# A change to a kernel

A Trainium2 kernel in raw Bass. Each change is traced through the code before it is run; then its result is given, and at the end why.

## The inputs

From the reference program:

~~~python
D_MODEL = 1024
BATCH = 1
SEQ = 256
DEPTH = 2
N_A_LAYERS = DEPTH // 2
N_B_LAYERS = DEPTH - N_A_LAYERS
PLE_DIM = 256
DN_ALPHA = (2.0 * DEPTH) ** 0.25
DN_BETA = (8.0 * DEPTH) ** -0.25
NORM_EPS = 1e-5
ML_HEADS = 8
ML_QK_DIM = D_MODEL // (2 * ML_HEADS)
ML_V_DIM = D_MODEL // ML_HEADS
ML_CHUNK = 64
ML_Q_END = ML_HEADS * ML_QK_DIM
ML_K_END = 2 * ML_HEADS * ML_QK_DIM
ML_V_END = ML_K_END + ML_HEADS * ML_V_DIM
ML_I_END = ML_V_END + ML_HEADS
ML_F_END = ML_I_END + ML_HEADS
ML_IN_COLS = ML_F_END + D_MODEL
MLA_HEADS = 8
MLA_NOPE_DIM = 128
MLA_ROPE_DIM = 64
MLA_V_DIM = 128
MLA_KV_RANK = 256
MLA_Q_RANK = 384
ROPE_THETA = 10000.0
ATTN_BLOCK = 128
PEER_HEADS = 8
PEER_N_KEYS = 128
PEER_N_EXPERTS = PEER_N_KEYS * PEER_N_KEYS
PEER_KEY_DIM = 256
PEER_HALF = PEER_KEY_DIM // 2
PEER_TOPK = 16
PEER_BLOCK = 128
DEPTH_2 = 1
RET_HEADS = 4
RET_QK_DIM = 128
RET_V_DIM = 256
RET_CHUNK = 128
RET_QK_W = RET_HEADS * RET_QK_DIM
RET_V_W = RET_HEADS * RET_V_DIM
def setup_inputs(seed=0):
    out = dict(first_inputs(seed))
    for name, value in second_inputs(seed + 1).items():
        if name != "x":
            out[name + "_2"] = value
    return out
def setup_inputs(seed=0):
    import zlib
    import numpy as np
    out = dict(_drawn_inputs(seed))
    spreads = {}
    factors = {'kv_norm_g': 4.924, 'b_q_norm_g': 6.532, 'na_rel_bias_2': 8.0, 'ffn2_post_norm_2': 3.654}
    for name, (base, spread) in spreads.items():
        noise = np.random.default_rng([zlib.crc32(name.encode()), seed]).standard_normal(out[name].shape)
        drawn = base * np.exp(spread * noise) if base else spread * noise
        out[name] = __import__('jax').numpy.asarray(drawn.astype(out[name].dtype))
    for name, factor in factors.items():
        out[name] = (out[name] * factor).astype(out[name].dtype)
    return out
~~~

## The kernel

This version passes the check below. Parts that the changes do not touch are left out, as marked.

~~~python
from contextlib import ExitStack
import numpy as np
import concourse.bass as bass
from concourse import mybir
P = 128
D = 1024
T = 256
TB = T // P
KC = D // P
RING = 4
BODY = 8
F32 = mybir.dt.float32
# ... lines 13 to 30 left out
H8 = 8
# ... lines 32 to 39 left out
GROUP = 4
# ... lines 41 to 44 left out
RET_H = 4
# ... lines 46 to 50 left out
STREAM = (
# ... lines 52 to 56 left out
    + [("rqk", 8), ("rv", 8), ("rg", 8), ("nqk", 8), ("nv", 4), ("g_ret", 8), ("g_na", 8)]
    + [("na_out", 4), ("ret_out", 8), ("mix_out", 8)]
    + [("ffn2_in", 2 * FF_TILES), ("ffn2_out", FF_TILES)]
)
ACC_ORDER = ["a_v", "a_og", "a_out", "v0", "ple_gate0", "kv_q_down", "uq_rope", "up_v", "b_out",
             "v1", "ple_gate1", "ffn1_out", "rqk", "rv", "rg", "nv", "g_ret", "g_na",
             "na_out", "ret_out", "mix_out", "ffn2_out"]
TURN_ORDER = ["ml_out", "ln0_0", "ln0_1", "ln1_0", "ln1_1", "x2", "rqk", "ret"]
# ... lines 65 to 86 left out
        out += [((name, "probs", h), 1)]
    return out + [((name, "out", H8 - 1), 1)]
def peer_slots(layer):
    return [(f"wq{layer}", 16), (f"scores{layer}", 8), (f"u{layer}", EXPERT_TILES + GROUPS),
            (f"ple_proj{layer}", 4)]
def u_slot(layer, j):
    return SLOT[f"u{layer}"] + j + min(max(j - FIRST_GROUP, 0), GROUPS)
def group_slot(layer, n):
    return u_slot(layer, FIRST_GROUP + n) + 1
def tiles_with_gates(layer, j):
    return (EXPERT_TILES - FIRST_GROUP - 1) * layer + j - FIRST_GROUP
def gated_before(j):
    return GROUP * min(max(j - FIRST_GROUP, 0), GROUPS)
def turn(name):
    return [(f"turn_{name}", 4)]
SLOT_ORDER = (
    [("gates", 1), ("a_qk", 8), ("gate_cols", 1)]
    + attention_order("ml", ["decay", "scores"], ["out"])
    + turn("ml_out") + turn("ln0_0") + peer_slots(0) + turn("ln0_1") + turn("x1")
    + [("latents", 3), ("up_k", 8), ("uq_nope", 8), ("rope", 2)]
    + attention_order("mla", ["scores"], ["probs", "out"])
    + turn("ln1_0") + peer_slots(1) + turn("ln1_1")
    + turn("rms1") + [("ffn1", 2 * FF_TILES)] + turn("rms2") + [("nqk", 8)] + turn("rqk")
    + spaced_order("na") + attention_order("ret", ["scores"], ["out"])
    + turn("ret") + turn("merged") + turn("rms3") + [("ffn2", 2 * FF_TILES)]
# ... lines 112 to 118 stand in the diff
TURNED_STAGES = ("a_out", "wq0", "ple_gate0", "kv_q_down", "wq1", "ple_gate1", "ffn1_in", "rqk", "ret_out", "mix_out",
                 "ffn2_in")
def low_on_pool(name, j):
    if name in TURNED_STAGES:
        return j == 0
    return name in ("u0", "u1") and (j < FIRST_GROUP or (j < FIRST_GROUP + GROUPS and j % 2 == 1))
def low_counts():
    out, done = [], [0, 0]
    for name, n in STREAM:
        for j in range(n if name in SPLIT_STAGES else 0):
            k = int(low_on_pool(name, j))
            done[k] += 1
            out.append((k, done[k]))
    return out
LOW = low_counts()
SLOT = starts(SLOT_ORDER)
SECOND = starts([(name, n - (FIRST_GROUP if name in ("u0", "u1") else 0)) for name, n in STREAM
                 if name in ("wq0", "u0", "wq1", "u1", "ffn1_in", "nqk", "ffn2_in")])
ACC = {name: n for n, name in enumerate(ACC_ORDER)}
TURN = {name: n for n, name in enumerate(TURN_ORDER)}
DIAG = {name: n for n, name in enumerate(DIAG_TURNS)}
ROW_SETS = [2, 2, 2, 2, 1, 1, 1]
def program(nc, a, out):
    with ExitStack() as ctx:
        def sbuf(name, shape, dt=F32):
            return ctx.enter_context(nc.sbuf_tensor(name, shape, dt))
        def sem(name):
            return ctx.enter_context(nc.semaphore(name))
        ps = ctx.enter_context(nc.psum_tensor("ps", [P, 8, 512], F32))
        ring = sbuf("ring", [P, RING, D])
        big_at = nc.sbuf_base
        big = sbuf("big", [P, EXPERT_TILES * T])
# ... lines 151 to 172 left out
        def buf(at, *shape):
            return shaped(big[:, at:at + int(np.prod(shape))], *shape)
        BK = 2048
# ... lines 176 to 178 left out
        def bank(s):
            return ps[:, 4 + s % 4, :]
# ... lines 181 to 195 left out
        TIf = shaped(ps[:, 1, :], TB, 2 * H8, TOPK)
        firsts = shaped(ps[:, 2, :], TB, 2 * H8, TOPK)
        FI = shaped(SC[:, 2048:2304].bitcast(U32), TB, H8, TOPK)
        halves = [SC[:, 2304 + k * T:2304 + (k + 1) * T].bitcast(U32) for k in range(2)]
        HL = shaped(ps[:, 0, :], 2, TB, H8, TOPK)
        FV = shaped(SC[:, 3328:3584], TB, H8, TOPK)
        route_index = [shaped(tops[:, k * T:(k + 1) * T], TB, H8, TOPK) for k in range(2)]
        def expert_rows(j, turns):
            at = turns * (BODY * T) + j * T
            return big[:, at:at + T] if isinstance(turns, int) else big[:, ds(at, T)]
        tiles_hi = sem("tiles_hi")
        tiles_low = [sem("tiles_low_dve"), sem("tiles_low_pool")]
        seconds_here = sem("seconds_here")
        gates_activated = sem("gates_activated")
        gelus_done = sem("gelus_done")
        diag_ready = sem("diag_ready")
        mean_ready = sem("mean_ready")
        sigmoids_here = sem("sigmoids_here")
        products_here = sem("products_here")
        first_summed = sem("first_summed")
        first_centred = sem("first_centred")
        first_scaled = sem("first_scaled")
        staged_hi = sem("staged_hi")
        staged = sem("staged")
# ... lines 220 to 225 stand in the diff
        tiles_begun = sem("tiles_begun")
        slot_full = [sem(f"slot_full{i}") for i in range(4)]
        slot_moved = [sem(f"slot_moved{i}") for i in range(4)]
        acc_full = sem("acc_full")
        acc_moved = sem("acc_moved")
        turn_ready = sem("turn_ready")
        act_step = sem("act_step")
        dve_step = sem("dve_step")
        pool_step = sem("pool_step")
        sqrt_wanted = sem("sqrt_wanted")
        sqrt_done = sem("sqrt_done")
        xt_in = sem("xt_in")
        x_in = sem("x_in")
        gate_w_in = sem("gate_w_in")
        consts_in = sem("consts_in")
        rows_in = sem("rows_in")
        rows_used = sem("rows_used")
        x_rows = sem("x_rows")
        p_in = sem("p_in")
        rope_in = sem("rope_in")
        mix_in = sem("mix_in")
        na_bias_in = sem("na_bias_in")
        zeros_set = sem("zeros_set")
        eps_set = sem("eps_set")
# ... lines 250 to 295 left out
        def take_high(act, name, j, turns=0):
            i = TILE[name] + j
            tile_here(act, i, turns * (BODY // RING))
            part_free(act, i, turns)
            nc.scalar.copy(part(w_hi, i)[:, used(name)], tile(i)[:, used(name)]).then_inc(tiles_hi, 1)
# ... lines 301 to 303 left out
        def take_low(eng, name, j, turns=0):
            i, n = TILE[name] + j, SPLIT[name] + j
            eng.wait_ge(tiles_hi, turns * BODY + n + 1)
            at = used(name)
            eng.tensor_tensor(part(w_lo, i)[:, at], tile(i)[:, at], part(w_hi, i)[:, at], ALU.subtract
                              ).then_inc(tiles_low[LOW[n][0]], 1)
# ... lines 310 to 319 left out
        def free(ins, s):
            return ins.then_inc(slot_moved[s % 4], 1)
        def acc_here(eng, name, tb=TB - 1):
# ... lines 323 to 328 left out
        def head_rows(h):
            return slice(64 * (h % 2), 64 * (h % 2) + 64)
# ... lines 331 to 376 left out
        act_hi = nc.alloc_sbuf_tensor_at("act_hi", [P, FF_TILES, T], F32R, offset=big_at)
        act_lo = nc.alloc_sbuf_tensor_at("act_lo", [P, FF_TILES, T], F32R, offset=big_at + 9 * BK * 4)
        act_f = buf(3 * BK + 1024, T)
        silu_g = buf(3 * BK, 4, T)
        gate_sum = buf(3 * BK + 1280, T)
        up_sum = buf(3 * BK + 1536, T)
        na_bias = buf(5 * BK, TB, H8, 4, 64)
        post_tmp = buf(7 * BK, TB, D)
        rqk = buf(0, TB, 2 * RET_H, 2, 64)
        rqk_rot = buf(BK, TB, 2 * RET_H, 2, 64)
        rqkT = buf(2 * BK, 2 * RET_H, T)
        ret_v = buf(3 * BK, TB, D)
        ret_g = buf(4 * BK, TB, D)
        na_qk = buf(7 * BK, KC, T)
        na_v = buf(8 * BK, TB, 512)
        ret_cos = buf(8 * BK + 1024, TB, 64)
        ret_sin = buf(8 * BK + 1152, TB, 64)
        na_colmask = buf(8 * BK + 1280, 64)
        ret_logit = buf(8 * BK + 1344, 2 * RET_H)
        ret_lg = buf(8 * BK + 1352, 4, 2 * RET_H)
        sig_ret = buf(9 * BK, TB, D)
        sig_na = buf(10 * BK, TB, D)
        ret_y = buf(11 * BK, TB, RET_H, 256)
        ret_d = buf(12 * BK, 2, 512)
# ... lines 401 to 407 stand in the diff
        ret_junk = buf(13 * BK, 256)
        merged = buf(0, TB, D)
        merged_tmp = buf(BK, TB, D)
        GAIN_ML, GAIN_KV, GAIN_Q, GAIN_FFN1, GAIN_MIX, GAIN_FFN2 = 0, 8, 10, 13, 21, 29
        CONSTS = [(ident[:], "ident"), (iota[:], "iota"), (ml_sel[0:H8], "ml_sel"), (ml_mask, "ml_mask"),
                  (cols[:], "cols")]
        CONST_LOADS = len(CONSTS)
        block = ctx.enter_context(nc.Block())
        @block.sync
        def _(sp):
            def load(name, w, j):
                i = TILE[name] + j
                if i >= RING:
                    before = TILE_NAMES[i - RING]
                    if before in SPLIT_STAGES:
                        low_here(sp, SPLIT[before] + i - RING - TILE[before])
                    else:
                        sp.wait_ge(tiles_begun, i - RING + 2)
                sp.dma_start(tile(i)[:, 0:w.shape[2]], w[j]).then_inc(tile_landed[i % RING], 16)
            def stream(name, w):
                n, j = w.shape[0], 0
                if n >= 3 * BODY:
                    for j in range(BODY):
                        load(name, w, j)
# ... lines 432 to 450 left out
        def _(pool):
# ... lines 452 to 465 left out
            def experts(layer):
                name = f"u{layer}"
                for j in range(BODY):
                    take_low(pool, name, j)
                with pool.Fori(1, LOOPED_U // BODY, 1) as turns:
                    for j in range(BODY):
                        take_low(pool, name, j, turns)
                for j in range(LOOPED_U, EXPERT_TILES):
                    if low_on_pool(name, j):
                        take_low(pool, name, j)
# ... lines 476 to 480 left out
                    if 0 <= n < GROUPS:
# ... lines 482 to 484 left out
                        nc.gpsimd.tensor_tensor(distance[:, n % 2], iota[:, None, :].to_broadcast([P, GROUP, P]),
                                                of[:, :, None].to_broadcast([P, GROUP, P]), ALU.subtract
# ... lines 487 to 503 left out
            take_low(pool, "a_out", 0)
            for layer in range(LAYERS):
                take_low(pool, f"wq{layer}", 0)
# ... lines 507 to 509 left out
                take_low(pool, f"ple_gate{layer}", 0)
                scale_first(f"ln{layer}_1")
                load_rows(2 * layer + 2)
                take_low(pool, AFTER_PEER[layer], 0)
# ... lines 514 to 525 left out
            take_low(pool, "rqk", 0)
            load_rows(5)
            take_low(pool, "ret_out", 0)
            take_low(pool, "mix_out", 0)
            sum_first("merged", merged, merged_tmp)
            take_low(pool, "ffn2_in", 0)
            load_rows(6)
        @block.tensor
        def _(pe):
            def begins_tile(mm):
                mm.then_inc(tiles_begun, 1)
            def to_acc(name, lhs, n, width=D):
                halves = [(f, min(512, width - 512 * f)) for f in range((width + 511) // 512)]
                for k in range(n):
                    i = TILE[name] + k
                    tile_here(pe, i)
                    for tb in range(TB):
                        if k == 0:
                            acc_free(pe, name, tb)
                        for f, cnt in halves:
                            mm = nc.tensor.matmul(acc[:, 2 * tb + f, 0:cnt], lhs(k, tb),
                                                  tile(i)[:, 512 * f:512 * f + cnt],
                                                  start=(k == 0), stop=(k == n - 1))
                            if tb == f == 0:
                                begins_tile(mm)
                mm.then_inc(acc_full, TB)
# ... lines 552 to 607 left out
            def split_wide(name, j, xs, k, first, last, turns=0, width=D, per_tile=1):
                halves = [(f, min(512, width - 512 * f)) for f in range((width + 511) // 512)]
                i = TILE[name] + j
                hi_here(name, j, turns)
                for tbs in ((0,), (1,)) if first or last else ((0, 1),):
                    if first:
                        acc_free(pe, name, tbs[0])
                    for n, (x, w) in enumerate(((xs[0], w_hi), (xs[1], w_hi), (xs[0], w_lo))):
                        if w is w_lo:
                            lo_here(name, j, turns)
                        for c in range(per_tile):
                            for tb in tbs:
                                for f, cnt in halves:
                                    at = c * width + 512 * f
                                    mm = nc.tensor.matmul(acc[:, 2 * tb + f, 0:cnt],
                                                          x[:, k + c, tb * P:(tb + 1) * P],
                                                          part(w, i)[:, at:at + cnt],
                                                          start=(first and n == 0 and c == 0),
                                                          stop=(last and n == 2 and c == per_tile - 1))
                                    if n == c == tb == f == 0:
                                        begins_tile(mm)
                    if last:
                        mm.then_inc(acc_full, 1)
            def split_to_acc(name, width=D, per_tile=1, turn=None):
                for k in range(0, KC, per_tile):
                    if turn and k % 2 == 0:
                        moved(pe, SLOT[f"turn_{turn}"] + k // 2)
                    split_wide(name, k // per_tile, (x_hi, x_lo), k, k == 0, k == KC - per_tile,
# ... lines 636 to 715 left out
            def tokens(src):
                return lambda k, tb: src[:, k, tb * P:(tb + 1) * P]
# ... lines 718 to 741 left out
            def ml_first(h):
# ... lines 743 to 748 left out
                r, q, k = head_rows(h), h // 2, 4 + h // 2
# ... lines 750 to 756 left out
            for h in range(H8):
                split_wide("a_og", h, (x_hi, x_lo), h, h == 0, h == H8 - 1)
# ... lines 759 to 773 left out
            def peer(layer):
# ... lines 775 to 833 left out
                def down(j, turns=0):
                    pe.wait_ge(staged, turns * BODY + (EXPERT_TILES * layer + j + 1))
                    split_wide(f"v{layer}", j, (x_hi, x_lo), j % BODY, j == 0, j == EXPERT_TILES - 1, turns)
# ... lines 837 to 875 left out
            to_acc("uq_rope", lambda k, tb: latT[:, 2 + k, tb * P:(tb + 1) * P], 3, width=512)
            up("up_k", 0, 2)
            to_acc("up_v", lambda k, tb: latT[:, k, tb * P:(tb + 1) * P], 2)
# ... lines 879 to 888 left out
            def mla_scores(h):
                s = SLOT[("mla", "scores", h)]
                slot_free(pe, s)
                r = head_rows(h)
# ... lines 893 to 910 left out
            def b_out_of(h):
                moved(pe, SLOT[("mla", "out", h)])
                split_wide("b_out", h, (x_hi, x_lo), h, h == 0, h == H8 - 1)
# ... lines 914 to 934 left out
            def ffn(n, turn):
# ... lines 936 to 944 left out
                for j in range(FF_TILES):
                    pe.wait_ge(inner_step, 3 * (FF_TILES * (n - 1) + j + 1))
                    split_wide(f"ffn{n}_out", j, (act_hi, act_lo), j, j == 0, j == FF_TILES - 1)
# ... lines 948 to 950 left out
            split_to_acc("rqk", turn="rms2")
            split_to_acc("rv")
            split_to_acc("rg")
            for j in range(8):
                split_twin("nqk", j, SLOT["nqk"] + j)
            turn_over("rqk", rqk_rot.rearrange("p t h a b -> p t (h a b)"))
            split_to_acc("nv", width=512, per_tile=2)
            def na_scores(h):
                s = SLOT[("na", "scores", h)]
                slot_free(pe, s)
                r = head_rows(h)
# ... lines 962 to 965 left out
            def na_out(h):
                moved(pe, SLOT[("na", "probs", h)])
                s = SLOT[("na", "out", h)]
                slot_free(pe, s)
                for m in range(TB):
                    mm = nc.tensor.matmul(bank(s)[head_rows(h), 0:T], na_v[:, m, h * 64:(h + 1) * 64],
                                          na_pT[:, h % 2, m * T:(m + 1) * T], start=(m == 0), stop=(m == 1))
                full(mm, s)
            moved(pe, SLOT["nqk"], 8)
            acc_gone(pe, "nv")
            na_scores(0)
            for h in range(H8):
                if h + 1 < H8:
                    na_scores(h + 1)
                if h:
                    na_out(h - 1)
                split_wide("g_ret", h, (x_hi, x_lo), h, h == 0, h == KC - 1)
                pe.wait_ge(probs_ready, H8 + h + 1)
                s = SLOT[("na", "probs", h)]
# ... lines 985 to 989 left out
                full(mm, s)
            na_out(H8 - 1)
            def ret_scores(h):
                s = SLOT[("ret", "scores", h)]
                slot_free(pe, s)
                for m in range(TB):
                    mm = nc.tensor.matmul(bank(s)[:, m * T:(m + 1) * T], rqkT[:, RET_H + h, m * P:(m + 1) * P],
                                          rqkT[:, h, :], start=True, stop=True)
                full(mm, s)
            moved(pe, SLOT["turn_rqk"], 4)
            acc_gone(pe, "rv")
            ret_scores(0)
            for h in range(RET_H):
                split_wide("g_na", 2 * h, (x_hi, x_lo), 2 * h, h == 0, False)
                if h + 1 < RET_H:
                    ret_scores(h + 1)
                split_wide("g_na", 2 * h + 1, (x_hi, x_lo), 2 * h + 1, False, h == RET_H - 1)
                moved(pe, SLOT[("ret", "scores", h)])
                s = SLOT[("ret", "out", h)]
                slot_free(pe, s)
                for tb in range(TB):
                    for m in range(TB):
                        at = m * T + tb * P
                        mm = nc.tensor.matmul(bank(s)[:, tb * T:(tb + 1) * T], ret_p[:, h % 2, at:at + P],
# ... lines 1014 to 1020 stand in the diff
            turn_sum("merged", merged, merged_tmp)
            split_to_acc("mix_out", turn="merged")
            turn_scaled("rms3")
            ffn(2, "rms3")
        @block.scalar
        def _(act):
            step = Steps(act, act_step)
            sqrts = [0]
            S = nc.scalar
            def sqrt_table():
                S.activation(spare[:], ident[:, 0:1], ACT.Sqrt)
            def square_roots(n, at=0):
                sqrts[0] += 1
                act.wait_ge(sqrt_wanted, sqrts[0])
                S.activation(col[:, 1, at:at + n], col[:, 0, at:at + n], ACT.Sqrt).then_inc(sqrt_done, 1)
            def sigmoid_table():
                S.activation(spare[:], ident[:, 0:1], ACT.Sigmoid)
            def rms_root(src, at):
                step.wait()
                step(S.activation(sq_junk, src, ACT.Square, accum_out=col[:, 2, at:at + 1]))
                step.wait()
                S.activation(col[:, 1, at:at + 1], col[:, 2, at:at + 1], ACT.Sqrt, scale=1.0 / D, bias=eps[:]
                             ).then_inc(sqrt_done, 1)
            def roots_by_block(name):
# ... lines 1045 to 1050 left out
            def turned(name, dst, gain=None):
                for q in range(2):
                    s = SLOT[f"turn_{name}"] + q
                    slot_here(act, s)
                    if gain is None:
                        free(S.copy(dst[:, 2 * q:2 * q + 2, :].rearrange("p a b -> p (a b)"), bank(s)), s)
                    else:
# ... lines 1058 to 1062 left out
                        free(ins, s)
            def turned_parts(name, gain=None):
                for q in range(4):
                    s = SLOT[f"turn_{name}"] + q
                    slot_here(act, s)
                    if gain is None:
                        ins = S.copy(x_hi[:, 2 * q:2 * q + 2, :].rearrange("p a b -> p (a b)"), bank(s))
# ... lines 1070 to 1074 left out
            def highs(name, first, last, following=None):
                for j in range(first, last):
                    take_high(act, name, j)
                if following:
                    take_high(act, following, 0)
            def split_from_slots(name, dst, n, first=1, following=None):
                for j in range(first, n + 2):
                    if j < n:
                        take_high(act, name, j)
                    elif j == n and following:
                        take_high(act, following, 0)
                    if j >= 2:
                        s = SLOT[name] + j - 2
                        slot_here(act, s)
                        free(S.copy(dst[:, j - 2, :], bank(s)[:, 0:T]), s)
            def take_second(name, n, s, turns=0):
                slot_here(act, s, turns * 2)
                S.copy(seconds[:, (SECOND[name] + n) % 4, :], bank(s)[:, T:2 * T]).then_inc(seconds_here, 1)
            def highs_and_seconds(name, n, following=None):
                for j in range(1, n + 2):
                    if j < n:
                        take_high(act, name, j)
                    elif j == n and following:
                        take_high(act, following, 0)
                    if j >= 2:
                        take_second(name, j - 2, SLOT[name] + j - 2)
            def from_slots(name, dst, n):
                for j in range(n):
                    s = SLOT[name] + j
                    slot_here(act, s)
                    free(S.copy(dst[:, j, :], bank(s)[:, 0:T]), s)
# ... lines 1106 to 1122 left out
            S.copy(x_hi[:], XT).then_inc(x_hi_ready, 1)
# ... lines 1124 to 1132 left out
            for tb in range(TB):
                acc_here(act, "a_v", tb)
                S.copy(ml_v[:, tb, :, 0:P], acc_rows(tb).rearrange("p (h n) -> p h n", h=H8)).then_inc(acc_moved, 1)
            act.wait_ge(gate_cols_ready, 1)
            def ml_decay(h):
# ... lines 1138 to 1146 left out
                free(ins, s)
            ml_decay(0)
            for h in range(H8):
                if h + 1 < H8:
                    take_high(act, "a_og", h + 1)
                    ml_decay(h + 1)
                else:
                    take_high(act, "a_out", 0)
                s = SLOT[("ml", "out", h)]
                slot_here(act, s)
                free(S.copy(ml_raw[:, :, h, :], bank(s).rearrange("p (t n) -> p t n", t=TB)[:, :, 0:129]), s)
# ... lines 1158 to 1164 left out
            def peer(layer):
# ... lines 1166 to 1168 left out
                for half in range(2):
                    for tb in range(TB):
                        for g in range(2):
# ... lines 1172 to 1174 left out
                            free(S.copy(SC[:, at:at + 512], bank(s)), s)
                def experts(j, turns=0):
                    s = u_slot(layer, j)
                    slot_here(act, s, turns * 2)
                    free(S.activation(expert_rows(j, turns), bank(s)[:, 0:T], ACT.Gelu), s)
# ... lines 1180 to 1199 left out
                def keep_gates(n):
# ... lines 1201 to 1203 left out
                    S.copy(expert_tokens[:, GROUP * n:GROUP * n + GROUP, tiles].rearrange("p t e -> p e t"),
# ... lines 1205 to 1214 left out
                for j in range(2, BODY):
                    take_high(act, f"u{layer}", j)
                    experts(j - 2)
                with act.Fori(1, EXPS_AT // BODY, 1) as turns:
                    for j in range(BODY):
                        take_high(act, f"u{layer}", j, turns)
# ... lines 1221 to 1223 left out
                for j in range(EXPS_AT, EXPERT_TILES):
                    take_high(act, f"u{layer}", j)
# ... lines 1226 to 1238 left out
                take_high(act, f"v{layer}", 0)
# ... lines 1240 to 1242 left out
                def stage(j, turns=0):
                    act.wait_ge(tiles_begun, turns * BODY + (TILE[f"v{layer}"] + j - BODY + 2))
                    S.copy(x_hi[:, j % BODY, :], expert_rows(j, turns)).then_inc(staged_hi, 1)
# ... lines 1246 to 1248 left out
                with act.Fori(0, EXPERT_TILES // BODY - 1, 1) as turns:
                    for j in range(BODY):
                        take_high(act, f"v{layer}", j + 1, turns)
                        stage(j + 2, turns)
                act.wait_ge(tiles_gated, tiles_with_gates(layer, EXPERT_TILES - 1))
                for j in range(EXPERT_TILES - BODY + 1, EXPERT_TILES):
                    take_high(act, f"v{layer}", j)
# ... lines 1256 to 1258 left out
                    if 0 <= n < 4:
                        s = SLOT[f"ple_proj{layer}"] + n
                        slot_here(act, s)
                        free(S.copy(ple_side[:, n // 2, 512 * (n % 2):512 * (n % 2) + 512], bank(s)), s)
                take_high(act, f"ple_gate{layer}", 0)
# ... lines 1264 to 1283 left out
            for tb in range(TB):
                step(S.copy(latent[:, tb, :], acc_rows(tb)[:, 0:LATENTS]))
# ... lines 1286 to 1296 left out
            for q, parts in enumerate((((0, GAIN_KV), (1, GAIN_KV + 1)), ((2, GAIN_Q), (3, GAIN_Q + 1)),
# ... lines 1298 to 1300 left out
                for c, (k, gain) in enumerate(parts):
                    src = bank(s)[:, c * T:(c + 1) * T]
                    ins = S.copy(latT[:, k, :], src) if gain is None else \
# ... lines 1304 to 1306 left out
                free(ins, s)
            for tb in range(TB):
                acc_here(act, "uq_rope", tb)
                ins = S.copy(q_rope[:, tb].rearrange("p a h c -> p h a c"),
# ... lines 1311 to 1315 left out
            for q in range(2):
                s = SLOT["rope"] + q
                slot_here(act, s)
                free(S.copy(q_ropeT[:, 2 * q:2 * q + 2, :].rearrange("p a b -> p (a b)"), bank(s)), s)
# ... lines 1320 to 1328 left out
            def probs_over(name, h, dst, width):
                s = SLOT[(name, "probs", h)]
                slot_here(act, s)
                free(S.copy(dst[:, h % 2, :], bank(s)[:, 0:width]), s)
            highs("b_out", 0, 2)
            exponents("mla", 0, 0, mla_p, ((0, P), (P, P + T)), MLA_SCALE)
            for h in range(H8):
                probs_over("mla", h, mla_pT, 384)
                if h >= 2:
                    take_high(act, "b_out", h)
# ... lines 1339 to 1342 left out
                S.copy(x_hi[:, h, :], bank(s)[:, 0:T]).then_inc(mla_out_hi, 1)
            take_high(act, "wq1", 0)
            roots_by_block("ln1_0")
            peer(1)
            def ffn(n):
# ... lines 1348 to 1353 left out
                def pair(j, turns=0):
                    take_high(act, f"ffn{n}_in", 2 * j + 1, turns)
                    take_second(f"ffn{n}_in", 2 * j, base + 2 * j, turns)
                    take_high(act, f"ffn{n}_in", 2 * j + 2, turns)
# ... lines 1358 to 1368 left out
                highs(f"ffn{n}_out", 4, FF_TILES, following="rqk" if n == 1 else None)
# ... lines 1370 to 1374 left out
                for tb in range(TB):
                    acc_here(act, name, tb)
                    rms_root(acc_rows(tb), tb)
            sqrt_table()
            act.wait_ge(eps_set, 1)
            pre_norm(lambda tb: (turn_ready, 2 * TURN["x2"] + tb + 1))
            turned_parts("rms1", GAIN_FFN1)
            ffn(1)
            post_norm("ffn1_out")
            pre_norm(lambda tb: (x_rows, tb + 1))
            turned_parts("rms2", GAIN_MIX)
            act.wait_ge(mix_in, 16 * 6)
            highs("rqk", 1, 4)
            log_sigmoid_part(ret_lg[:, 1, :], ret_logit, ret_lg[:, 0, :]).then_inc(logits_ready, 1)
            highs("rqk", 4, 8, following="rv")
            from_acc("rqk", lambda tb: rqk[:, tb].rearrange("p h a b -> p (h a b)"), ACT.Copy)
            highs("rv", 1, 8, following="rg")
            from_acc("rv", lambda tb: ret_v[:, tb, :], ACT.Copy)
            highs("rg", 1, 8, following="nqk")
            from_acc("rg", lambda tb: ret_g[:, tb, :], ACT.Silu)
            highs_and_seconds("nqk", 8, following="nv")
            turned("rqk", rqkT)
            highs("nv", 1, 4, following="g_ret")
            from_acc("nv", lambda tb: na_v[:, tb, :], ACT.Copy, width=512)
# ... lines 1399 to 1405 stand in the diff
                    na_out(h - 1)
                if h + 1 < H8:
                    take_high(act, "g_ret", h + 1)
                    exponents("na", H8, h + 1, na_s, ((0, T), (T, 2 * T)), 1.0)
                else:
                    take_high(act, "g_na", 0)
                probs_over("na", h, na_pT, 512)
            from_acc("g_ret", lambda tb: sig_ret[:, tb, :], ACT.Sigmoid)
            na_out(H8 - 1)
            def ret_decay(h):
                act.wait_ge(decay_wanted, h + 1)
                S.activation(ret_d[:, h % 2, :], ret_d[:, h % 2, :], ACT.Exp).then_inc(decay_ready, 1)
            ret_decay(0)
            for h in range(RET_H):
                if h + 1 < RET_H:
                    ret_decay(h + 1)
# ... lines 1422 to 1428 stand in the diff
                for tb in range(TB):
                    step.wait()
                    step(S.activation(ret_junk, bank(s)[:, tb * T:(tb + 1) * T], ACT.Square,
                                      accum_out=col[:, 3, RET_H * tb + h:RET_H * tb + h + 1]))
# ... lines 1433 to 1439 stand in the diff
            turned_parts("merged")
            highs("mix_out", 1, 4)
            sqrt_table()
            highs("mix_out", 4, 8, following="ffn2_in")
            post_norm("mix_out")
            pre_norm(lambda tb: (x_rows, TB + tb + 1))
            turned_parts("rms3", GAIN_FFN2)
            ffn(2)
            post_norm("ffn2_out")
        @block.vector
        def _(dve):
            step = Steps(dve, dve_step)
            counts = {"sqrt": 0, "rows": 0, "sums": 0}
            V = nc.vector
            def tt(out, x, y, op):
                step(V.tensor_tensor(out, x, y, op))
            def ts(out, x, s1, s2, op0, op1=None):
                step(V.tensor_scalar(out, x, s1, s2, op0, op1) if op1 is not None
                     else V.tensor_scalar(out, x, s1, None, op0))
            def stt(out, x, s, y, op0, op1):
                step(V.scalar_tensor_tensor(out=out, in0=x, scalar=s, in1=y, op0=op0, op1=op1))
            def wait():
                step.wait()
            def by_halves(op):
# ... lines 1464 to 1476 left out
            def turned(name, dst, gain=None):
                for q in range(2, 4):
                    s = SLOT[f"turn_{name}"] + q
                    slot_here(dve, s)
                    if gain is None:
                        free(V.tensor_copy(dst[:, 2 * q:2 * q + 2, :].rearrange("p a b -> p (a b)"), bank(s)), s)
                    else:
# ... lines 1484 to 1489 left out
                        free(ins, s)
            def turned_parts(name, gain=None):
                for q in range(4):
                    s = SLOT[f"turn_{name}"] + q
                    dve.wait_ge(x_hi_ready, 4 * PART_TURNS.index(name) + q + 2)
                    if gain is None:
                        c = slice(2 * q, 2 * q + 2)
                        ins = V.tensor_tensor(x_lo[:, c, :], bank(s).rearrange("p (a b) -> p a b", a=2),
                                              x_hi[:, c, :], ALU.subtract)
                    else:
                        for c in range(2):
                            k = 2 * q + c
                            ins = V.scalar_tensor_tensor(out=x_lo[:, k, :], in0=bank(s)[:, c * T:(c + 1) * T],
                                                         scalar=cols[:, gain + k:gain + k + 1], in1=x_hi[:, k, :],
                                                         op0=ALU.mult, op1=ALU.subtract)
                    free(ins, s)
            def lows(name, first, last, following=None):
                for j in range(first, last):
                    take_low(dve, name, j)
                if following:
                    take_low(dve, following, 0)
            def add_second(name, n, s, dst, turns=0):
                dve.wait_ge(seconds_here, turns * BODY + SECOND[name] + n + 1)
                free(V.tensor_tensor(dst, bank(s)[:, 0:T], seconds[:, (SECOND[name] + n) % 4], ALU.add), s)
            def lows_and_sums(name, first, n, dst, rest=None):
                for j in range(first, n + 2):
                    if j < n:
                        take_low(dve, name, j)
# ... lines 1518 to 1534 left out
            def layer_norm(name, turn):
                for tb, total in enumerate((X[:, 0, :], acc_rows(1))):
                    acc_here(dve, name, tb)
                    ins = V.scalar_tensor_tensor(out=total, in0=X[:, tb, :], scalar=DN_ALPHA, in1=acc_rows(tb),
# ... lines 1539 to 1557 left out
                for f in range(2):
                    at = slice(512 * f, 512 * f + 512)
                    V.scalar_tensor_tensor(out=X[:, 1, at], in0=total[:, at], scalar=mv[:, 1, 0:1],
                                           in1=rows[:, 0, at], op0=ALU.subtract, op1=ALU.mult).then_inc(turn_ready, 1)
# ... lines 1562 to 1580 left out
            def lows_and_rows(name, turn):
                for j in range(1, 8):
                    take_low(dve, name, j)
# ... lines 1584 to 1610 left out
            V.tensor_tensor(x_lo[:], XT, x_hi[:], ALU.subtract).then_inc(xt_split, 1)
            lows("a_qk", 0, 2)
# ... lines 1613 to 1622 left out
            lows("a_qk", 2, 3)
# ... lines 1624 to 1626 left out
            tt(R(4), R(4), R(2), ALU.subtract)
            wait()
            step(V.tensor_tensor_scan(R(5), R(10), R(4), 0.0, ALU.mult, ALU.add))
            lows("a_qk", 3, 5)
            wait()
            tt(R(6), R(0), R(5), ALU.subtract)
            wait()
            step(V.tensor_tensor_scan(R(7), R(6), R(11), 0.0, ALU.max, ALU.add))
            lows("a_qk", 5, 7)
# ... lines 1636 to 1639 left out
            lows("a_qk", 7, 8)
            lows("a_v", 0, 8, following="a_og")
# ... lines 1642 to 1647 left out
            def weighted_scores(h):
# ... lines 1649 to 1653 left out
                free(V.scalar_tensor_tensor(out=ml_p[:, h % 2, :], in0=bank(s)[:, 0:384], scalar=ML_SCALE,
                                            in1=ml_w[:, h % 2, :], op0=ALU.mult, op1=ALU.mult), s)
            def head_stats(h):
# ... lines 1657 to 1663 left out
                for tb in range(TB):
                    ts(ml_hn[:, tb, h * P:(h + 1) * P], ml_raw[:, tb, h, 0:P], mv[:, H8 * tb + h, 0:1], None,
                       ALU.subtract)
            weighted_scores(0)
            for h in range(H8):
                if h + 1 < H8:
                    take_low(dve, "a_og", h + 1)
# ... lines 1671 to 1688 left out
            def gated_heads(tb, features):
                for h in range(features.start // P, features.stop // P):
# ... lines 1691 to 1695 left out
            lows("a_out", 1, 8)
# ... lines 1697 to 1711 left out
            def routing(layer):
# ... lines 1713 to 1735 left out
                tt(fv, fv, top[:, :, None].to_broadcast([P, 16, TOPK]), ALU.subtract)
# ... lines 1737 to 1761 left out
            def peer(layer):
# ... lines 1763 to 1769 left out
                def rows_of(n):
                    if n >= 2:
                        slot_here(dve, group_slot(layer, n - 2))
                    tokens = slice(GROUP * n, GROUP * n + GROUP)
                    over = lambda v: v[:, :, None].to_broadcast([P, GROUP, P])
                    tt(gated_rows[:, n % 2], iota[:, None, :].to_broadcast([P, GROUP, P]),
                       over(routes[:, 0, tokens]), ALU.is_equal)
                    wait()
                    V.tensor_tensor(gated_rows[:, n % 2], gated_rows[:, n % 2], over(routes[:, 1, tokens]), ALU.mult
                                    ).then_inc(gate_rows, 1)
                def apply_gates(n):
# ... lines 1781 to 1784 left out
                    free(V.tensor_tensor(h, h, bank(s).rearrange("p (t e) -> p e t", t=GROUP)[:, tiles, :], ALU.mult),
# ... lines 1786 to 1794 left out
                for j in range(FIRST_GROUP, EXPERT_TILES):
# ... lines 1796 to 1800 left out
                    if not low_on_pool(f"u{layer}", j):
                        take_low(dve, f"u{layer}", j)
# ... lines 1803 to 1806 left out
                take_low(dve, f"v{layer}", 0)
# ... lines 1808 to 1810 left out
                def stage(j, turns=0):
                    dve.wait_ge(staged_hi, turns * BODY + (EXPERT_TILES * layer + j + 1))
                    V.tensor_tensor(x_lo[:, j % BODY, :], expert_rows(j, turns), x_hi[:, j % BODY, :],
                                    ALU.subtract).then_inc(staged, 1)
                stage(0)
                stage(1)
                with dve.Fori(0, EXPERT_TILES // BODY - 1, 1) as turns:
                    for j in range(BODY):
                        take_low(dve, f"v{layer}", j + 1, turns)
                        stage(j + 2, turns)
                for j in range(EXPERT_TILES - BODY + 1, EXPERT_TILES):
                    take_low(dve, f"v{layer}", j)
# ... lines 1823 to 1838 left out
            lows("kv_q_down", 1, 2)
            tt(X[:, 1, :], X[:, 1, :], ple_sig[:, 1, :], ALU.add)
            lows("kv_q_down", 2, 4)
# ... lines 1842 to 1852 left out
            ts(turns_[:], turns_[:], ROUND, None, ALU.subtract)
# ... lines 1854 to 1866 left out
            lows("kv_q_down", 4, 8)
            dve.wait_ge(sines_ready, 1)
            def rotate(o1, o2, x1, x2, cos, sin, tmp, pause=lambda n: None):
# ... lines 1870 to 1875 left out
                tt(o1, o1, tmp, ALU.subtract)
# ... lines 1877 to 1929 left out
            lows("b_out", 0, 2)
            mla_max(0)
            for h in range(H8):
# ... lines 1933 to 1936 left out
                if h >= 2:
                    take_low(dve, "b_out", h)
                s = SLOT[("mla", "out", h)]
                dve.wait_ge(mla_out_hi, h + 1)
                free(V.tensor_tensor(x_lo[:, h, :], bank(s)[:, 0:T], x_hi[:, h, :], ALU.subtract), s)
            layer_norm("b_out", "ln1_0")
            peer(1)
            def ffn(n):
                base, looped = SLOT[f"ffn{n}"], 2 * FF_TILES // BODY
                def product(j, turns=0):
# ... lines 1947 to 1956 left out
                    V.tensor_tensor(act_lo[:, at, :], inner, act_hi[:, at, :], ALU.subtract).then_inc(inner_step, 1)
                    dve.wait_ge(inner_step, k + 3)
                def pair(j, turns=0):
                    take_low(dve, f"ffn{n}_in", 2 * j + 1, turns)
                    add_second(f"ffn{n}_in", 2 * j, base + 2 * j, gate_sum, turns)
                    take_low(dve, f"ffn{n}_in", 2 * j + 2, turns)
# ... lines 1963 to 1971 left out
                lows(f"ffn{n}_out", 1, FF_TILES)
# ... lines 1973 to 1978 left out
            lows("rqk", 1, 5)
# ... lines 1980 to 1983 left out
            for tb in range(TB):
                v = na_bias[:, tb].rearrange("p h r c -> p (h r) c")
                tt(v, v, na_colmask[:, None, :].to_broadcast([P, 32, 64]), ALU.add)
                lows("rqk", 5 + 2 * tb, min(7 + 2 * tb, 8))
            wait()
            tt(ret_lg[:, 3, :], ret_lg[:, 2, :], ret_lg[:, 1, :], ALU.subtract)
            lows("rv", 0, 2)
            acc_gone(dve, "rqk")
            for tb in range(TB):
                bc = lambda v: v[:, None, :].to_broadcast([P, 2 * RET_H, 64])
                rotate(rqk_rot[:, tb, :, 0, :], rqk_rot[:, tb, :, 1, :], rqk[:, tb, :, 0, :], rqk[:, tb, :, 1, :],
                       bc(ret_cos[:, tb]), bc(ret_sin[:, tb]),
                       rot_tmp[:, 0, :].rearrange("p (h c) -> p h c", c=64),
                       pause=lambda n: take_low(dve, "rv", 2 + 3 * tb + n))
            wait()
            dve.sem_inc(turn_ready, 2)
            lows("rg", 0, 8)
            lows_and_sums("nqk", 0, 8, na_qk)
            take_low(dve, "nv", 0)
            turned("rqk", rqkT)
            lows("nv", 1, 4, following="g_ret")
            nparts = ((0, T), (T, 2 * T))
            def na_max(h):
                s = SLOT[("na", "scores", h)]
                slot_here(dve, s)
                if h >= 2:
                    slot_here(dve, SLOT[("na", "probs", h - 2)])
                for tb in range(TB):
                    stt(na_s[:, h % 2, tb * T:(tb + 1) * T], bank(s)[:, tb * T:(tb + 1) * T], NA_SCALE,
                        na_bias[:, tb, h].rearrange("p r c -> p (r c)"), ALU.mult, ALU.add)
# ... lines 2014 to 2019 stand in the diff
                if h + 1 < H8:
                    na_max(h + 1)
# ... lines 2022 to 2027 stand in the diff
                wait()
                stt(exponent, ret_up, ret_lg[:, 3, h:h + 1], exponent, ALU.mult, ALU.add)
                wait()
                dve.sem_inc(decay_wanted, 1)
            ret_exponent(0)
            for h in range(RET_H):
                if h + 1 < RET_H:
                    ret_exponent(h + 1)
                s = SLOT[("ret", "scores", h)]
                slot_here(dve, s)
                dve.wait_ge(decay_ready, h + 1)
                if h >= 2:
                    slot_here(dve, SLOT[("ret", "out", h - 2)])
                step(V.scalar_tensor_tensor(out=ret_p[:, h % 2, :], in0=bank(s), scalar=RET_SCALE,
                                            in1=ret_d[:, h % 2, :], op0=ALU.mult, op1=ALU.mult))
                wait()
                dve.sem_inc(slot_moved[s % 4], 1)
                if h + 1 < RET_H:
# ... lines 2046 to 2054 stand in the diff
                        ret_g[:, tb, h * T:(h + 1) * T], ALU.mult, ALU.mult)
            by_halves(gated_retention)
            def gated_from(name, dst, gate):
                for tb in range(TB):
                    acc_here(dve, name, tb)
                    V.tensor_tensor(dst[:, tb, :], gate[:, tb, :], acc_rows(tb), ALU.mult).then_inc(acc_moved, 1)
            acc_moved_up_to("g_na", TB - 1)
            gated_from("na_out", merged, sig_na)
            turned_parts("ret")
            lows("ret_out", 1, 8)
            products("merged", lambda tb: acc_here(dve, "ret_out", tb), merged_tmp, sig_ret)
            turned_parts("merged")
            lows("mix_out", 1, 8)
            post_norm("mix_out", 1.0)
            pre_norm()
            turned_parts("rms3", GAIN_FFN2)
            ffn(2)
            post_norm("ffn2_out", 0.5, True)
def tall(w):
    n = w.shape[1] // P
    return np.ascontiguousarray(w.reshape(KC, P, n, P).transpose(2, 1, 0, 3)).reshape(n, P, D)
def wide(w):
    return np.ascontiguousarray(w.reshape(-1, P, w.shape[1]))
def by_feature(v):
    return np.ascontiguousarray(v.T.reshape(-1, P, v.shape[0]).transpose(1, 0, 2))
# ... lines 2080 to 2106 left out
def layout(i):
# ... lines 2108 to 2113 left out
    m = {
# ... lines 2115 to 2127 left out
        "rqk": wide(wmix[:, 0:1024]), "rv": wide(wmix[:, 1024:2048]), "rg": wide(wmix[:, 2048:3072]),
        "nqk": tall(wmix[:, 3072:4096]),
        "nv": np.ascontiguousarray(wmix[:, 4096:4608].reshape(4, 2, P, 512).transpose(0, 2, 1, 3)).reshape(4, P, D),
        "g_ret": wide(wmix[:, 4608:5632]), "g_na": wide(wmix[:, 5632:6656]),
        "ret_out": wide(i["w_ret_out_2"][0]), "na_out": wide(i["w_na_out_2"][0]),
        "mix_out": wide(i["w_mix_out_2"][0]),
# ... lines 2134 to 2166 left out
~~~

## The check

Each version is built for the chip and then run in the instruction-level simulator with its race detector on. The run must end, and the outputs must be finite and agree with the reference within bounds. A version can fail by a data race, a semaphore race, a deadlock, NaN or inf, wrong values, a read of memory that it has not written, or a refusal by the build. The simulator fills memory that was never written with NaN and refuses most reads of bytes that still belong to an earlier tile. The race detector takes semaphore waits and drains, with what follows from them, as order. Queue order serves between TensorE's matmuls and transposes, except in the row-tile case below; on another engine it does not order a compute instruction's write after an earlier compute instruction's read, whatever the distance. It also counts as data races, when nothing orders them, two engines on one PSUM bank and 32-partition quadrant, reads included; two matmuls from different row tiles of one tiling mode into one bank and quadrant; and two Pool instructions in which different Q7 cores both read or both write the same 16 partitions, the cores being counted from each operand's start partition. A wait on an engine's compute instruction covers its earlier compute instructions. Most reads of SBUF or PSUM bytes last written under another tensor's name are refused, padding included.

## Change 1, to the kernel above

~~~diff
--- before.py
+++ after.py
@@ -112,7 +112,7 @@
 )
 TILE = starts(STREAM)
 SPLIT_STAGES = {"a_qk", "a_v", "a_og", "a_out", "b_out", "wq0", "u0", "v0", "ple_gate0", "kv_q_down", "wq1", "u1", "v1", "ple_gate1", "ffn1_in", "ffn1_out",
-                "rqk", "rv", "rg", "nqk", "nv", "g_ret", "g_na", "ret_out", "mix_out", "ffn2_in", "ffn2_out"}
+                "rqk", "rv", "rg", "nqk", "nv", "g_ret", "g_na", "na_out", "ret_out", "mix_out", "ffn2_in", "ffn2_out"}
 PART_TURNS = ["ml_out", "ln0_0", "ln0_1", "x1", "ln1_0", "ln1_1", "rms1", "rms2", "ret", "merged", "rms3"]
 SPLIT = starts([(name, n if name in SPLIT_STAGES else 0) for name, n in STREAM])
 TILE_NAMES = [name for name, n in STREAM for _ in range(n)]
@@ -220,6 +220,7 @@
         x_hi_ready = sem("x_hi_ready")
         xt_split = sem("xt_split")
         mla_out_hi = sem("mla_out_hi")
+        na_out_hi = sem("na_out_hi")
         routes_here = sem("routes_here")
         routes_turned = sem("routes_turned")
         tile_landed = [sem(f"tile_landed{i}") for i in range(RING)]
@@ -401,7 +402,8 @@
         ret_p = buf(12 * BK + 1024, 2, 512)
         na_s = buf(13 * BK, 2, 512)
         na_pT = buf(13 * BK + 1024, 2, 512)
-        na_oT = buf(14 * BK, 4, T)
+        na_hi = nc.alloc_sbuf_tensor_at("na_hi", [P, 4, T], F32R, offset=big_at)
+        na_lo = nc.alloc_sbuf_tensor_at("na_lo", [P, 4, T], F32R, offset=big_at + 1024 * 4)
         ret_up = buf(14 * BK + 1024, 512)
         ret_down = buf(15 * BK, 512)
         rot_tmp = buf(15 * BK + 512, 2, 512)
@@ -1014,7 +1016,8 @@
                                               ret_v[:, m, h * T:(h + 1) * T], start=(m == 0), stop=(m == 1))
                 full(mm, s)
             moved(pe, SLOT[("na", "out", H8 - 1)])
-            to_acc("na_out", tokens(na_oT), 4)
+            for j in range(4):
+                split_wide("na_out", j, (na_hi, na_lo), j, j == 0, j == 3)
             turn_over("ret", ret_y.rearrange("p t h n -> p t (h n)"))
             split_to_acc("ret_out", turn="ret")
             acc_gone(pe, "na_out")
@@ -1399,7 +1402,7 @@
             def na_out(h):
                 s = SLOT[("na", "out", h)]
                 slot_here(act, s)
-                free(S.copy(na_oT[head_rows(h), h // 2, :], bank(s)[head_rows(h), 0:T]), s)
+                S.copy(na_hi[head_rows(h), h // 2, :], bank(s)[head_rows(h), 0:T]).then_inc(na_out_hi, 1)
             exponents("na", H8, 0, na_s, ((0, T), (T, 2 * T)), 1.0)
             for h in range(H8):
                 if h:
@@ -1422,7 +1425,9 @@
                     highs("g_na", 2 * h + 1, 2 * h + 3)
                 else:
                     take_high(act, "g_na", 2 * h + 1)
+                    take_high(act, "na_out", 0)
                     from_acc("g_na", lambda tb: sig_na[:, tb, :], ACT.Sigmoid)
+                    take_high(act, "na_out", 1)
                 s = SLOT[("ret", "out", h)]
                 slot_here(act, s)
                 step(S.copy(ret_y[:, :, h, :], bank(s).rearrange("p (t n) -> p t n", t=TB)))
@@ -1433,7 +1438,9 @@
                 step.wait()
                 act.sem_inc(slot_moved[s % 4], 1)
             act.sem_inc(sums_ready, 1)
+            take_high(act, "na_out", 2)
             square_roots(8)
+            take_high(act, "na_out", 3)
             take_high(act, "ret_out", 0)
             turned_parts("ret")
             highs("ret_out", 1, 8, following="mix_out")
@@ -2014,6 +2021,11 @@
                 wait()
                 dve.sem_inc(slot_moved[s % 4], 1)
                 maxima(h, na_s[:, h % 2], nparts, 1.0)
+            def na_low(h):
+                s = SLOT[("na", "out", h)]
+                dve.wait_ge(na_out_hi, h + 1)
+                free(V.tensor_tensor(na_lo[head_rows(h), h // 2, :], bank(s)[head_rows(h), 0:T],
+                                     na_hi[head_rows(h), h // 2, :], ALU.subtract), s)
             na_max(0)
             for h in range(H8):
                 normalise(H8, h, na_s, nparts)
@@ -2022,6 +2034,8 @@
                     take_low(dve, "g_ret", h + 1)
                 else:
                     take_low(dve, "g_na", 0)
+                if h:
+                    na_low(h - 1)
             def ret_exponent(h):
                 exponent = ret_d[:, h % 2, :]
                 ts(exponent, ret_down, ret_lg[:, 3, RET_H + h:RET_H + h + 1], None, ALU.mult)
@@ -2046,9 +2060,14 @@
                     lows("g_na", 2 * h + 1, 2 * h + 3)
                 else:
                     lows("g_na", 2 * h + 1, 2 * h + 2)
+                if h == 0:
+                    na_low(H8 - 1)
+            lows("na_out", 0, 3)
             mean_square_roots(2 * RET_H, T, RMS_EPS, src=3)
             acc_gone(dve, "rg")
             def gated_retention(tb, features):
+                if tb == 0 and features.start:
+                    take_low(dve, "na_out", 3)
                 for h in range(features.start // T, features.stop // T):
                     k = RET_H * tb + h
                     stt(ret_y[:, tb, h, :], ret_y[:, tb, h, :], col[:, 1, k:k + 1],
~~~

### Trace

1. Hunks in order.
- `SPLIT_STAGES` gains `na_out`: four tiles enter the `SPLIT` and `LOW` counts, and SP waits on their low parts before reusing ring slots.
- New semaphore `na_out_hi`.
- `na_oT` (14*BK) is replaced by `na_hi` at `big_at` and `na_lo` at `big_at + 4096`, both [P, 4, 256] F32R.
- PE: `to_acc("na_out", ...)` becomes four `split_wide` calls.
- ACT: `na_out(h)` writes `na_hi` and increments `na_out_hi`; it no longer frees the slot.
- ACT: four `take_high` calls for `na_out`, tiles 0 and 1 around `from_acc("g_na")`, tiles 2 and 3 around `square_roots(8)`.
- DVE: `na_low(h)` writes `na_lo` and frees the slot; it is called for h-1 in the na loop and for head 7 in the ret loop at h == 0.
- DVE: `lows("na_out", 0, 3)`, then tile 3 inside `gated_retention`.

2. Tile counts. `SPLIT`, `LOW` and the SP wait all derive from `SPLIT_STAGES`. `low_on_pool("na_out", j)` is false, since the name is neither in `TURNED_STAGES` nor u0/u1. DVE therefore owes four lows, and the diff issues 0, 1, 2 and 3 once each, between those of g_na and ret_out. ACT issues highs 0, 1, 2, 3 after g_na 7 and before ret_out 0. Stream order is kept on both engines.

3. Who held the bytes of `na_hi`/`na_lo` before? Floats 0..1023 and 1024..2047 of `big` are `rqk = buf(0, TB, 2*RET_H, 2, 64)`, 2*8*2*64 = 2048 floats. Its last printed reader is DVE `rotate`, followed by `wait()` and `dve.sem_inc(turn_ready, 2)`. PE turns `rqk_rot` before it issues the na matmuls, and ACT `na_out(0)` waits for such a matmul through `slot_here`. The chain from the rotate reads to the first `na_hi` write is present.

4. First writes and reads under the new names. For h = 0, ACT writes rows 0..63 of chunk 0; h = 1 writes rows 64..127; h = 7 fills rows 64..127 of chunk 3. All 4 x 128 rows x 256 columns are covered. DVE `na_low(h)` waits `na_out_hi >= h + 1`, then reads the PSUM slot and `na_hi`. That also puts ACT's read of the bank before DVE's. It has one PSUM input and one SBUF input, with the same start quadrant for both and for the output. It is a legal operand set.

5. Do slots deadlock with the freeing moved to DVE? At h = 1, DVE runs normalise(1), na_max(2), `take_low` g_ret 2, then `na_low(0)`. PE issues scores(2) before out(0), so na_max(2) does not depend on that free. At h = 7, `na_low(6)` runs; head 7 follows in the ret loop at h == 0. DVE there first needs ret scores 0, and lows g_na 1..2. PE issues these without `moved(("na","out",7))`, which it asks only ahead of na_out. Slot reuse is four back. `spaced_order` is not printed, but if out 7 ends it, the first ret slot to reuse it is four later, past scores 0, scores 1 and out 0. No cycle shows in the printed lines.

6. Do the tile waits around na_out cycle? ACT takes high 2 after `sums_ready`, then waits for DVE's root request. DVE gives lows 0..2 before that request, and each needs only highs 0..2. ACT takes high 3 after the roots; DVE takes low 3 in the second half of tb 0, after the roots have come. PE needs low 3 for tile 3 only. ret_out 0 in the ring needs low na_out 0, already given. `part_free` is left out; a demand that an earlier tile has begun is met by PE, which can run na_out 0..2 with what is given and can begin tile 3 with its high. No loop found.

7. Is the accumulator used correctly? For tile 0, `first` is true: `acc_free` for tb 0 and then tb 1, with `start` on n == 0. Tiles 1 and 2 use tbs (0, 1) together. Tile 3 has `last`, `stop` on n == 2, and `mm.then_inc(acc_full, 1)` once per tb, 2 in all. That equals the former `then_inc(acc_full, TB)` in total, but the first increment now comes before the tb 1 matmuls of tile 3.

8. Who writes the bytes of `na_hi`/`na_lo` next? `merged = buf(0, TB, D)`: `merged[:, 0, :]` is floats 0..1023, exactly `na_hi`; `merged[:, 1, :]` is floats 1024..2047, exactly `na_lo`. The writer is DVE:
`gated_from("na_out", merged, sig_na)`: for each tb, `acc_here(dve, name, tb)`, then `V.tensor_tensor(dst[:, tb, :], gate[:, tb, :], acc_rows(tb), ALU.mult)`.
The question is whether PE has finished with `na_hi` when tb = 0 is written.

9. PE at j = 3, `last` true, tbs = (0,): three terms by two halves, six matmuls, and acc_full +1. Then tbs = (1,): n = 0 reads `na_hi[:, 3, 128:256]`, n = 1 reads `na_lo[:, 3, 128:256]`, n = 2 reads `na_hi[:, 3, 128:256]` again, then +1. The `na_hi` range is floats 3*256+128 = 896 up to 1023. DVE's tb = 0 write covers 0..1023, thus 896..1023 too.

10. Does another wait order the two? The body of `acc_here` is left out, but its default `tb=TB - 1` and the per-block increments of `split_wide` show a count per tb; with tb = 0 it is met by the first increment. Before it DVE has `by_halves(gated_retention)` and `acc_moved_up_to("g_na", TB - 1)`, which concern ret_y and the freed g_na accumulator. DVE's low 3 comes before the PE matmuls that use it, and orders nothing after them. `turned_parts("ret")`, which does wait for PE turns issued after na_out, stands after `gated_from`. So nothing orders the tb 1 matmuls' reads of `na_hi` before DVE's write. In the old code acc_full rose by TB only after the last matmul, and `na_oT` lay at 14*BK, so the overlap is new.

11. The tb = 1 write onto `na_lo` waits for the second increment, attached to the last matmul. The Trainium skill (TensorE page) states that matmuls complete in program order, so that half is safe. The fault is confined to `merged[:, 0, :]` against `na_hi`.

12. Forecast: the unordered write-after-read in steps 8 to 10 holds on every schedule as a missing order, and a race detector should report it. Wrong sums in na_out for tokens 128..255, or a refused read under another name, could come from the same bytes on some timings, but rank after the race. No earlier fault was found in slots, tiles or semaphores.

Verdict before the run: it fails with a data race (chance of passing: 6 in 100).

### Result

The version failed with a data race.

~~~text
RaceCondition: Single-core race (core 0)
WRITE(big) without proper synchronization with prior op READ(na_hi_51) which is PE instruction #12302, but this WRITE is only synchronized with PE instructions through #12296.
Prior Instruction I-11861 :  PE Matmult out=[dt.float32@ps_set+1536:[[4096, 128], [1, 512]]] in=[dt.float32r@w_lo_set+1536:[[2048, 128], [1, 512]], dt.float32r@na_hi_51_set+896:[[1024, 128], [1, 128]]] start_tensor_calc=False stop_tensor_calc=True tile_size=(128, 128) tile_position=(0, 0)  update:S[acc_full]++1
Current Instruction I-22349 : DVE TensorTensor wait:S[acc_full]>=37 out=[dt.float32@big_set:[[32768, 128], [1, 1024]]] in=[dt.float32@big_set+20480:[[32768, 128], [1, 1024]], dt.float32@ps_set:[[4096, 128], [1, 1024]]] op=AluOpType.mult  update:S[acc_moved]++1
~~~

## Trying a fix

Steps 8 to 10 found this. `acc_full` >= 37 covers PE through #12296; #12302, the last tb 1 matmul, reads `na_hi` at 896 while DVE writes `big` 0..1023. The tb 0 product must wait for both increments; waiting in `gated_from` keeps the layout.

~~~diff
--- before.py
+++ after.py
@@ -2076,5 +2076,5 @@
             def gated_from(name, dst, gate):
                 for tb in range(TB):
-                    acc_here(dve, name, tb)
+                    acc_here(dve, name)
                     V.tensor_tensor(dst[:, tb, :], gate[:, tb, :], acc_rows(tb), ALU.mult).then_inc(acc_moved, 1)
             acc_moved_up_to("g_na", TB - 1)
~~~

With its default block, `acc_here` should wait for 38, the increment on the last tb 1 matmul, so every read of `na_hi` and `na_lo` precedes both products. PE needs neither product to finish `na_out`, and DVE has already given low 3, so no deadlock should arise. The counts stay as they are. What remains is a fault later in the run that the race hid, such as wrong values or a stale name; none shows in the printed lines. Chance of passing: 88 in 100.

The patched version passed the check.

The run confirms that waiting for both increments orders the `na_hi` reads before the tb 0 product; the patched version was not run on a chip. It is a cure. It gives up the overlap of that product with the tb 1 matmuls. The try's "must wait for both increments" holds only while `na_hi` stays under `merged[:, 0, :]`; moving it is another place to mend. The forecast's 38 rests on the left-out body of `acc_here`.

## Why change 1 failed

The rule is that a DVE write over bytes that PE reads must be ordered after those reads by semaphore waits or drains, or by what follows from them. It comes from the check's text on what the race detector takes as order. Before the change, `na_oT` at 14*BK lay apart from `merged`, and `acc_full` rose only after the last matmul.

A chip has the same hazard: engines run independently, and the Trainium skill's overview calls unsynchronised concurrent access to the same memory a real hazard.

The trace in hindsight. The forecast was right, and for the reported cause. Steps 8 to 10 decided it.

Step 5 rested on the unprinted `spaced_order`, step 6 on the unprinted `part_free`, and step 10 on the unprinted `acc_here`. The message's wait value, with PE covered six matmuls short, settles the last. The patched version keeps the same slots and tile waits, so in the simulator it closes the deadlock doubts of steps 5 and 6. Of step 12's other outcomes, wrong sums would follow from the same overlap, which the patched version keeps in memory but puts in order; its pass shows neither wrong values nor a refused read.

To carry over. When a matmul group starts signalling each token block separately, check that what the consumer writes after the first signal does not overlap operands that the later block still reads, unless another wait puts the write after those reads. Compare the byte ranges of operand and destination wherever both are placed in one buffer.
